# A change to a kernel

A Trainium2 kernel in Tile for eight cores. Each change is traced through the code before it is run; then its result is given, and at the end why.

## The inputs

From the reference program:

~~~python
D_MODEL = 1024
BATCH = 1
SEQ = 512
DEPTH = 1
D_MIX = D_MODEL
HEAD_DIM = 64
D_RWKV = D_MIX // 2
D_NSA = D_MIX - D_RWKV
RWKV_HEADS = D_RWKV // HEAD_DIM
NSA_Q_HEADS = D_NSA // HEAD_DIM
NSA_KV_HEADS = 2
NSA_GROUP = NSA_Q_HEADS // NSA_KV_HEADS
D_KV = NSA_KV_HEADS * HEAD_DIM
LORA_W = 64
LORA_A = 64
LORA_G = 128
RWKV_SIZES = (D_RWKV, D_RWKV, D_RWKV, LORA_W, LORA_A, LORA_G)
N_RWKV_COLS = sum(RWKV_SIZES)
CMP_BLOCK = 32
CMP_STRIDE = 16
CMP_HIDDEN = 256
SEL_BLOCK = 64
SEL_TOPK = 16
WINDOW = 512
Q_BLOCK = 128
NSA_SIZES = (D_NSA, D_KV, D_KV, D_KV, D_KV, D_KV, D_KV, 3 * NSA_Q_HEADS)
N_NSA_COLS = sum(NSA_SIZES)
N_IN = N_RWKV_COLS + N_NSA_COLS
D_FF = -(-8 * D_MODEL // (3 * 256)) * 256
NORM_EPS = 1e-6
GN_EPS = 64e-5
NEG = -1e30
BIG = 1e30
kernel_name = 'hybrid_rwkv7_nsa_block'
~~~

The reference program's inputs, by name, type and shape, before any split over the cores:

~~~text
x: bfloat16 [1, 512, 1024]
norm1_g: bfloat16 [1, 1024]
w_in: bfloat16 [1, 1024, 3096]
mu_shift: bfloat16 [1, 1792]
rwkv_w0: bfloat16 [1, 512]
rwkv_w2: bfloat16 [1, 64, 512]
rwkv_a0: bfloat16 [1, 512]
rwkv_a2: bfloat16 [1, 64, 512]
rwkv_g2: bfloat16 [1, 128, 512]
rwkv_k_k: bfloat16 [1, 512]
rwkv_k_a: bfloat16 [1, 512]
rwkv_r_k: bfloat16 [1, 8, 64]
rwkv_lnx_w: bfloat16 [1, 512]
rwkv_lnx_b: bfloat16 [1, 512]
nsa_pe_k: bfloat16 [1, 32, 64]
nsa_pe_v: bfloat16 [1, 32, 64]
nsa_cmp_k_w1: bfloat16 [1, 2048, 256]
nsa_cmp_k_w2: bfloat16 [1, 256, 64]
nsa_cmp_v_w1: bfloat16 [1, 2048, 256]
nsa_cmp_v_w2: bfloat16 [1, 256, 64]
w_out: bfloat16 [1, 1024, 1024]
norm2_g: bfloat16 [1, 1024]
ffn_w_gate: bfloat16 [1, 1024, 2816]
ffn_w_up: bfloat16 [1, 1024, 2816]
ffn_w_down: bfloat16 [1, 2816, 1024]
norm_f_g: bfloat16 [1024]
~~~

## The kernel

This version passes the check below. Parts that the changes do not touch are left out, as marked.

~~~python
import ml_dtypes
import numpy as np
import concourse.bass as bass
import concourse.tile as tile
from concourse import mybir
BF = mybir.dt.bfloat16
F32 = mybir.dt.float32
I32 = mybir.dt.int32
A = mybir.ActivationFunctionType
O = mybir.AluOpType
AX = mybir.AxisListType
GROUPS = [list(range(8))]
ALL = ("core_a", "core_b", "hbm")
NEG = -1e30
CUT = 240
LW = -float(np.exp(-0.5))
def input_shard_spec():
    return {
        "rwkv_w0": (None, ALL),
        "rwkv_w2": (None, None, ALL),
        "rwkv_a0": (None, ALL),
        "rwkv_a2": (None, None, ALL),
# ... lines 23 to 34 left out
K_ID, K_ID2, K_LA, K_L8, K_U8, K_O8, K_O16, K_O32, K_IND = 0, 128, 192, 320, 384, 448, 512, 576, 640
K_CM = 642
K_N = 707
# ... lines 38 to 54 left out
def core_table():
    t = np.zeros((8, 128, 2), np.float32)
    for c in range(8):
        t[c, :, 0] = 2.0 ** -(c + 1.0)
        t[c, 64 * (c % 2) : 64 * (c % 2) + 64, 1] = 1.0
    return t
def kernel(tc, ins, outs):
# ... lines 62 to 69 left out
    ):
        k = Kern()
        k.tc, k.nc, k.ins, k.outs = tc, tc.nc, ins, outs
        k.W, k.C, k.P, k.R, k.PA, k.PB, k.PO = W, C, P, R, PA, PB, PO
        k.hall = P.tile([128, 8, 31], BF, name="hall")
        k.gall = P.tile([128, 8, 396], BF, name="gall")
# ... lines 76 to 78 left out
        k.evr = P.tile([128, 8, 128], BF, name="evr")[:]
        k.gsg = P.tile([128, 8, 64], BF, name="gsg")
        k.fat = P.tile([128, 8, 520], BF, name="fat")
        k.fa = [k.fat[:, :, 0:CUT], k.fat[:, :, CUT:512]]
        k.fs = P.tile([128, 8, 8], F32, name="fs")[:]
        k.xt = P.tile([128, 4, 1024], BF, name="xt")
# ... lines 85 to 88 left out
class Kern:
    def psa(self, name, shape=(128, 512), dt=F32):
        return self.PA.tile(list(shape), dt, tag="a", name=name)
    def psb(self, name, shape=(128, 512), dt=F32):
        return self.PB.tile(list(shape), dt, tag="b", name=name)
    def xv(self, c0, n):
        return self.xt[:].rearrange("p a b -> p (a b)")[:, c0 : c0 + n]
    def pso(self, name, shape=(128, 512), dt=F32):
        return self.PO.tile(list(shape), dt, tag="o", name=name)
    def run(self):
        nc = self.nc
        self.V, self.S, self.G, self.T = nc.vector, nc.scalar, nc.gpsimd, nc.tensor
        self.ldq = []
        self.loads()
        E = mybir.EngineType
        with self.tc.manual_schedule(engines={E.PE, E.DVE, E.Activation, E.Pool}):
            self.stage_a()
            self.inc_n = None
            rw, ns = self.rwkv(), self.nsa()
            done = False
            for n in rw:
                for _ in range(n or 0):
                    if not done:
                        done = next(ns, "end") == "end"
            for _ in ns:
                pass
            self.tail()
    def a2a(self, i, dst, src):
        return self.cc.remote_dma_broadcast_einops(dst, src, remote_sem=self.cc.sems[i], rearrange="R p S f -> S p R f")
    def gather(self, i, dst, src):
        return self.cc.remote_dma_broadcast_einops(dst, src, remote_sem=self.cc.sems[i], repeat="R p c -> S p R c")
    def wait(self, i, inc, dst):
        self.cc.wait_inc(self.cc.sems[i], inc, acquire=[dst])
    def loads(self):
        nc, ins, W, C, P = self.nc, self.ins, self.W, self.C, self.P
        V, S, G, T = self.V, self.S, self.G, self.T
# ... lines 125 to 127 left out
        self.ones = C.tile([128, 512], BF, name="ones")
        V.memset(self.ones[:], 1.0)
        tl = C.tile([128, 1], F32, name="tl")
        V.memset(tl[:], 0.0)
        self.act(tl[:], tl[:], A.Tanh)
        ct = nc.inline_tensor(const_table(), name="const_tab")
# ... lines 134 to 136 left out
        self.ct = C.tile([128, K_N], BF, name="ct")
        S.dma_start(out=self.ct[:], in_=ct[:, :])
        g1r = self.g1r = C.tile([8, 128], BF, name="g1r")
        S.dma_start(out=g1r[:], in_=ins["norm1_g"][0, :].rearrange("(k p) -> k p", p=128))
        rows = self.rows = C.tile([32, 128], BF, name="rows")
        V.memset(rows[:], 0.0)
        r3 = rows[:].rearrange("r (a b) -> r a b", a=2)
        lora2 = self.lora2 = W.tile([128, 2, 64], BF, name="lora2")
        pid_s = nc.sync.partition_id()
        self.pid_v = nc.vector.partition_id()
        self.wr = W.tile([128, 8, 3, 64], BF, name="wr")
        self.wl = W.tile([128, 8, 256], BF, name="wl")
        mrkv = mu[0, 0:1536].rearrange("(i h c) -> i h c", i=3, h=8)[:, bass.ds(pid_s, 1), :]
        sy.dma_start(out=r3[0:3], in_=mrkv.to_broadcast([3, 2, 64]))
        for i, nm in ((7, "rwkv_w0"), (8, "rwkv_a0"), (9, "rwkv_k_k"), (10, "rwkv_k_a")):
# ... lines 152 to 156 left out
        pid_g = self.pid_g = nc.gpsimd.partition_id()
        G.dma_start(out=r3[3:5], in_=mu[0, 1536:1664].rearrange("(i o c) -> i o c", i=2, o=1).to_broadcast([2, 2, 64]))
        for h in range(2):
            hs = slice(64 * h, 64 * h + 64)
            G.dma_start(out=lora2[hs, 0, :], in_=ins["rwkv_w2"][0])
        G.dma_start(out=r3[11:12], in_=ins["rwkv_r_k"][0, 0:1, :].unsqueeze(1).to_broadcast([1, 2, 64]))
        G.dma_start(out=rows[5:6, :], in_=mu[0:1, 1664:1792])
        G.dma_start(out=rows[16:24, :], in_=ins["norm2_g"][0, :].rearrange("(k p) -> k p", p=128))
        for h in range(2):
            hs = slice(64 * h, 64 * h + 64)
            G.dma_start(out=lora2[hs, 1, :], in_=ins["rwkv_a2"][0])
        self.core = C.tile([128, 2], F32, name="core")
        G.dma_start(out=self.core[:], in_=kt[bass.ds(pid_g, 1), :, :].rearrange("a p o -> (a p) o"))
        self.g2w = W.tile([128, 64], BF, name="g2w")
        G.dma_start(out=self.g2w[:], in_=ins["rwkv_g2"][0])
        self.per = C.tile([32, 128], BF, name="per")
        G.dma_start(out=self.per[:, 0:64], in_=ins["nsa_pe_k"][0])
        G.dma_start(out=self.per[:, 64:128], in_=ins["nsa_pe_v"][0])
        self.lnx = C.tile([128, 2, 64], BF, name="lnx")
        G.dma_start(out=self.lnx[:, 0], in_=ins["rwkv_lnx_w"][0, :].partition_broadcast(128))
        G.dma_start(out=self.lnx[:, 1], in_=ins["rwkv_lnx_b"][0, :].partition_broadcast(128))
        wn = self.wn = W.tile([128, 8, 516], BF, name="wn")
        gk = pid_s // 4
        for slot, src in enumerate((0, 1, 2, 4, 3, 5)):
            self.ld(wn[:, :, 64 + 64 * slot : 128 + 64 * slot], wv[:, :, bass.ds(gk * 64 + (2304 + 128 * src), 64)])
        self.ld(wn[:, :, 448:460], wv[:, :, bass.ds(gk * 12 + 3072, 12)])
        self.ld(self.wr[:, :, 2, :], wv[:, :, bass.ds(pid_s * 64 + 1024, 64)])
        self.ld(wn[:, :, 0:64], wv[:, :, bass.ds(pid_s * 64 + 1792, 64)])
        self.ld(self.wl[:, :, 128:256], wv[:, :, 1664:1792])
        w1 = self.w1 = W.tile([128, 32, 64], BF, name="w1")
        self.ld(w1[0:64], ins["nsa_cmp_k_w1"][0].rearrange("(l d) h -> d l h", d=64))
        self.ld(w1[64:128], ins["nsa_cmp_v_w1"][0].rearrange("(l d) h -> d l h", d=64))
        w2c = self.w2c = W.tile([128, 4, 64], BF, name="w2c")
        self.ld(w2c[0:64], ins["nsa_cmp_k_w2"][0].rearrange("(c p) d -> p c d", p=64))
        self.ld(w2c[64:128], ins["nsa_cmp_v_w2"][0].rearrange("(c p) d -> p c d", p=64))
        xres = self.xres = P.tile([128, 1024], BF, name="xres")
        xg = x[0].rearrange("(h c t) d -> h c t d", h=2, c=4)
        for h in range(2):
            self.ld(
                xres[64 * h : 64 * h + 64, :],
                xg[h, bass.ds(pid_s // 2, 1)].rearrange("a t d -> (a t) d"),
            )
        self.gf = C.tile([128, 128], BF, name="gf")
        gfv = ins["norm_f_g"][:]
        for c0, f, o in ((0, 80, 0), (640, 48, 80)):
            src = gfv[c0 : c0 + 8 * f].rearrange("(r f) -> r f", r=8)[bass.ds(pid_s, 1), :]
            self.ld(self.gf[:, o : o + f], src.rearrange("a f -> (a f)").partition_broadcast(128))
        self.wo = W.tile([128, 8, 1024], BF, name="wo")
        wov = ins["w_out"][0].rearrange("(k p) c -> p k c", p=128)
        for k in (4, 5, 6, 7, 0, 1, 2, 3):
            self.ld(self.wo[:, k], wov[:, k])
        self.wg = W.tile([128, 8, 1408], BF, name="wg")
        self.wu = W.tile([128, 8, 1408], BF, name="wu")
        for k in range(8):
            for t, nm in ((self.wg, "ffn_w_gate"), (self.wu, "ffn_w_up")):
                self.ld(t[:, k], ins[nm][0, 128 * k : 128 * k + 128, :])
        self.rst = C.tile([128, 4, 64], F32, name="rst")
        V.memset(self.rst[:], 1.0)
        V.memset(self.rst[:, :, 0:1], 0.0)
        self.Pd = P.tile([128, 4, 66], F32, name="Pd")
        V.memset(self.Pd[:, :, 0:2], 1.0)
        self.ident = self.ct[:, K_ID : K_ID + 128]
        self.ident2 = self.ct[:, K_ID2 : K_ID2 + 64]
        self.ib = C.tile([128, 512], F32, name="ib")
        G.iota(self.ib[:], pattern=[[-1, 512]], base=384, channel_multiplier=1, allow_small_or_imprecise_dtypes=True)
        self.ic = C.tile([128, 4, 31], F32, name="ic")
        G.iota(self.ic[:], pattern=[[128, 4], [-16, 31]], base=-31, channel_multiplier=1, allow_small_or_imprecise_dtypes=True)
        self.anyok = C.tile([128, 4], F32, name="anyok")
        G.memset(self.anyok[:], 1.0)
        G.affine_select(self.anyok[:], self.anyok[:], pattern=[[128, 4]], compare_op=O.is_ge, fill=0.0, base=-31, channel_multiplier=1)
        slope = self.core[:, 0:1]
        G.tensor_scalar(self.ib[:], self.ib[:], slope, None, O.mult)
        G.affine_select(self.ib[:], self.ib[:], pattern=[[-1, 512]], compare_op=O.is_ge, fill=-NEG, base=384, channel_multiplier=1)
        G.tensor_scalar(self.ic[:], self.ic[:], slope, None, O.mult)
        G.affine_select(self.ic[:], self.ic[:], pattern=[[128, 4], [-16, 31]], compare_op=O.is_ge, fill=-NEG, base=-31, channel_multiplier=1)
    WARM = 14
    DEPTH = 3
    def ld(self, out, in_, after=None):
        b = self.nc.sync.dma_start(out=out, in_=in_)
        q = self.ldq
        first = after or (q[-self.DEPTH] if len(q) >= self.DEPTH else None)
        if first is not None:
            self.tc.add_manual_dep(
                b.ins, first.name, mybir.DependencyInfo(mybir.DependencyClass.Sync, mybir.DependencyReason.DATA), reason="load pace"
            )
        q.append(b.ins)
    def load_down(self, after):
        W, sy = self.W, self.nc.sync
        wdv = self.ins["ffn_w_down"][0].rearrange("(k p) c -> p k c", p=128)
        parts = [(5, None), (4, "wn"), (2, "w1")]
        self.wd = []
        k0 = 0
        for i, (n, tag) in enumerate(parts):
            t = W.tile([128, n, 1024], BF, name=f"wd{i}", tag=tag or f"wd{i}")
            for q in range(n):
                self.ld(t[:, q], wdv[:, k0 + q, :], after if i == 0 and q < self.DEPTH else None)
                self.wd.append(t[:, q])
            k0 += n
    def act(self, out, in_, func, **kw):
        return self.S.activation(out, in_, func, **kw)
    def rsqrt_steps(self, dst, src, shape, name):
        V, R = self.V, self.R
        hx = R.tile(shape, F32, name=f"hx_{name}")
        t = R.tile(shape, F32, name=f"nt_{name}")
        y0 = R.tile(shape, I32, name=f"y0_{name}")
        y1 = R.tile(shape, F32, name=f"y1_{name}")
        V.tensor_scalar(y0[:], src.bitcast(I32), -0.5, 1597463007.0, O.mult, O.add)
        V.tensor_scalar(hx[:], src, -0.5, None, O.mult)
        y = y0[:].bitcast(F32)
        yield 0
# ... lines 267 to 274 left out
    def rsqrt(self, *args):
        for _ in self.rsqrt_steps(*args):
            pass
    def rsqrt_cols(self, pairs):
        V, R = self.V, self.R
        n = len(pairs)
        def cols(nm, dt=F32):
            return [R.tile([128, 1], dt, name=f"{nm}_{i}") for i in range(n)]
        x, hx, y0, t, y1, y2 = cols("cx"), cols("chx"), cols("cy0", I32), cols("ct"), cols("cy1"), cols("cy2")
        for i, (a, b) in enumerate(pairs):
            if b is None:
                V.tensor_scalar(x[i][:], a, 1024e-6, None, O.add)
            else:
                V.tensor_scalar(x[i][:], a, b, 1024e-6, O.add, O.add)
        for i in range(n):
# ... lines 290 to 300 left out
    def stage_a(self):
        P, R, C = self.P, self.R, self.C
        V, S, G, T = self.V, self.S, self.G, self.T
# ... lines 304 to 307 left out
        def warm(n):
            for _ in range(n):
                T.matmul(wp[:], self.ones[:, 0:128], self.ones[:], start=True, stop=True)
# ... lines 311 to 314 left out
        g1c = C.tile([128, 8], F32, name="g1c")
        xt = self.xt
        ssq = P.tile([128, 4], F32, name="ssq")
        ssx = P.tile([128, 1], F32, name="ssx")
        def sq_a(i, n, acc):
            j = R.tile([128, 1024], BF, name="junk", tag="sb0")
            act(j[:, 0:n], xt[:, i, 0:n], A.Square, accum_out=acc)
        def sq_v(i, n, acc):
            j = R.tile([128, 1024], BF, name="junk", tag="sb1")
            V.tensor_tensor_reduce(j[:, n:], xt[:, i, n:], xt[:, i, n:], 1.0, 0.0, O.mult, O.add, acc)
# ... lines 325 to 332 left out
        rstd = P.tile([128, 4], F32, name="rstd1")
        self.rsqrt(rstd[:], ssq[:], [128, 4], "n1")
        dgs = []
        for i in range(4):
            dg = P.tile([128, 128], BF, name=f"diag{i}")
# ... lines 338 to 357 left out
        us = self.us = P.tile([128, 8, 128], BF, name="us")
        V.tensor_copy(us[:], uT[:, :, bass.ds((self.pid_v % 4) * 128 + 8, 128)])
        ug = self.ug = P.tile([128, 8, 65], BF, name="ug")
# ... lines 361 to 363 left out
        cs = self.cs = C.tile([128, 32], F32, name="cs")
        V.tensor_copy(cs[:], cp[:, 0:32])
        om = self.om = C.tile([128, 12], F32, name="om")
        V.tensor_scalar(om[:], cs[:, 0:12], -1.0, 1.0, O.mult, O.add)
        hw = self.hw = C.tile([128, 4], F32, name="hw")
        V.tensor_scalar(hw[:], cs[:, 7:11], 0.5, None, O.mult)
        c0 = self.c0 = C.tile([128, 1], F32, name="c0")
        V.tensor_scalar(c0[:], cs[:, 10:11], -0.5, 1.0, O.mult, O.add)
        self.rkb = C.tile([128, 1], BF, name="rkb")
        V.tensor_copy(self.rkb[:], cp[:, 11:12])
    def proj(self, name, lw):
        t = self.psa(name)
        for k in range(8):
            for half in range(2):
                self.T.matmul(
                    t[64 * half : 64 * half + 64, 0:257],
                    lw(k),
                    self.uT[:, k, 7 + 256 * half : 264 + 256 * half],
                    start=(k == 0),
                    stop=(k == 7),
                )
        return t
    def shift(self, pt, i, dt, name):
        tt = self.R.tile([128, 256], F32, name="sh")
        self.act(tt[:], pt[:, 0:256], A.Copy, scale=self.cs[:, i : i + 1])
        o = self.P.tile([128, 256], dt, name=name)
        self.V.scalar_tensor_tensor(o[:], pt[:, 1:257], self.om[:, i : i + 1], tt[:], O.mult, O.add)
        return o
    def shift_full(self, pt, i, dt, name, eng=None):
        tt = self.R.tile([128, 513], F32, name="shf", tag="sb1")
        (eng or self.V).memset(tt[:, 0:1], 0.0)
        self.act(tt[:, 1:513], pt[:], A.Copy, scale=self.cs[:, i : i + 1])
        o = self.P.tile([128, 512], dt, name=name)
        self.V.scalar_tensor_tensor(o[:], pt[:], self.om[:, i : i + 1], tt[:, 0:512], O.mult, O.add)
        return o
    def heat(self, tile, n, cols=512):
        for _ in range(n):
            self.T.matmul(tile[:, 0:cols], self.ones[:, 0:128], self.ones[:, 0:cols], start=True, stop=True)
    def hc(self, fn):
        for c in range(4):
            for h in range(2):
                fn(slice(64 * h, 64 * h + 64), h, c)
    def rwkv(self):
        P, R, C = self.P, self.R, self.C
        V, S, G, T = self.V, self.S, self.G, self.T
        act, cs, hw = self.act, self.cs, self.hw
        wr, wl, ct = self.wr, self.wl, self.ct
        def v4(t):
            return t[:].rearrange("p (c t) -> p c t", c=4)
        def t256(name, dt=F32):
            return P.tile([128, 256], dt, name=name)
# ... lines 415 to 421 left out
        sp = self.psa("sp", (128, 2, 2))
# ... lines 423 to 426 left out
        s4 = R.tile([128, 4], F32, name="s4")
        V.tensor_scalar(s4[:], sp[:].rearrange("p j h -> p (j h)"), 1e-24, None, O.max)
        rn = R.tile([128, 4], F32, name="rn")
        self.rsqrt(rn[:], s4[:], [128, 4], "kk")
        rnx = P.tile([128, 2, 2, 64], BF, name="rnx")
# ... lines 432 to 465 left out
        AR = P.tile([128, 4, 2, 64], BF, name="AR")
# ... lines 467 to 484 left out
        PC = Pd[:, :, 65:66]
        N8 = P.tile([128, 4, 64], BF, name="N8")
        G1 = P.tile([128, 4, 3, 64], BF, name="G1")
        G2 = P.tile([128, 4, 2, 64], BF, name="G2")
        def mk(c0, n=64):
            return ct[:, c0 : c0 + n].unsqueeze(1).to_broadcast([128, 4, n])
        n8t = P.tile([128, 4, 64], BF, name="n8t")
        V.tensor_tensor(N8[:], p3[:], mk(K_L8), O.mult)
        V.tensor_tensor(n8t[:], p1[:, :, 0:64], mk(K_U8), O.mult)
        p1_ = P.tile([128, 4, 64], BF, name="p1_")
        p1t = P.tile([128, 4, 64], BF, name="p1t")
# ... lines 496 to 498 left out
        def qmm(name, g, l, r, add=None, n=64):
            t = self.psa(name, (128, 2, n))
            for h in range(2):
                hs = slice(64 * h, 64 * h + 64)
                if add is not None:
                    T.matmul(t[hs], self.ident2[hs, :], add[hs, 2 * g : 2 * g + 2], start=True, stop=False)
                for c in range(2):
                    T.matmul(t[hs, c], l[hs, 2 * g + c], r[hs, 2 * g + c], start=(add is None), stop=(add is None or c == 1))
            return t
        def evv(dst, g, t):
            V.tensor_copy(dst[:, 2 * g : 2 * g + 2], t[:])
        def evs(dst, g, t):
            act(dst[:, 2 * g : 2 * g + 2], t[:], A.Copy)
        def t4(name):
            return P.tile([128, 4, 64], BF, name=name)
# ... lines 514 to 553 left out
        dPC = P.tile([128, 4, 64], F32, name="dPC")
        G.tensor_tensor(dPC[:], mk(K_ID2), PC.to_broadcast([128, 4, 64]), O.mult)
        yield 2
        nat = P.tile([128, 3, 4, 64], BF, name="nat")
        for lv in range(3):
            y = t4(f"y{lv}")
            for g in range(2):
                a = qmm("yp", g, lofs[lv], t_)
                (evv if g == 0 else evs)(y, g, a)
            if lv == 0:
                vc_ps = self.psa("vcp", (128, 4, 65))
                self.hc(lambda hs, h, c: T.matmul(vc_ps[hs, c, :], v_[hs, 64 * c : 64 * c + 64], ct[hs, K_CM : K_CM + 65], start=True, stop=True))
                nt_ps = self.psa("natp", (128, 4, 64), BF)
                self.hc(lambda hs, h, c: T.transpose(nt_ps[hs, c, :], AR[hs, c, 0, :], self.ident2[hs, :]))
                act(nat[:, 0], vc_ps[:, :, 0:64], A.Copy)
                vm = P.tile([128, 4], F32, name="vm")
                act(vm[:], vc_ps[:, :, 64], A.Copy)
                act(nat[:, 1], nt_ps[:], A.Copy)
                V.tensor_tensor(G2[:].rearrange("p c q t -> p c (q t)"), p2[:], mk(K_LA, 128), O.mult)
            if lv == 1:
                nt_ps = self.psa("natp", (128, 2, 4, 64), BF)
                for i, f in enumerate((bh, kh)):
                    self.hc(lambda hs, h, c: T.transpose(nt_ps[hs, i, c, :], f[hs, 64 * c : 64 * c + 64], self.ident2[hs, :]))
                V.tensor_copy(G1[:, :, 2, :], nt_ps[:, 0])
                act(nat[:, 2], nt_ps[:, 1], A.Copy)
            yield 2
            nt = t4(f"t{lv}")
            ntt = t4(f"tt{lv}") if lv < 2 else None
            for g in range(2):
                b = qmm("tp_", g, tt, y, t_)
                if lv < 2:
                    c = qmm("ttp_", g, y, tt, tt)
                    evs(ntt, g, c)
                    evv(nt, g, b)
                else:
                    (evv if g == 0 else evs)(nt, g, b)
            t_, tt = nt, ntt
            if lv == 1:
                lvp = self.psa("lvp", (128, 4, 64))
                self.hc(lambda hs, h, c: T.matmul(lvp[hs, c, :], G2[hs, c, 0, :], nat[hs, 0, c, :], start=True, stop=True))
                LV = t4("LV")
                act(LV[:], lvp[:], A.Copy)
            yield 2
        FZ = P.tile([128, 4, 2, 64], BF, name="FZ")
        for g in range(2):
            fz = self.psa("fz", (128, 2, 128))
            for c in range(2):
                for h in range(2):
                    hs = slice(64 * h, 64 * h + 64)
                    T.matmul(fz[hs, c], t_[hs, 2 * g + c], G1[hs, 2 * g + c, 1:3].rearrange("p q t -> p (q t)"), start=True, stop=True)
            dst = FZ[:, 2 * g : 2 * g + 2].rearrange("p c q t -> p c (q t)")
            if g == 0:
                V.tensor_copy(dst, fz[:])
            else:
                act(dst, fz[:], A.Copy)
        yield 1
        qT, MT = t4("qT"), t4("MT")
        for g in range(2):
            cm = self.psa("cm", (128, 2, 2, 64))
            for c in range(2):
                for h in range(2):
                    hs = slice(64 * h, 64 * h + 64)
                    T.matmul(cm[hs, c].rearrange("p q t -> p (q t)"), nat[hs, 1, 2 * g + c], FZ[hs, 2 * g + c].rearrange("p q t -> p (q t)"), start=True, stop=True)
            gs_ = slice(2 * g, 2 * g + 2)
            V.tensor_tensor(MT[:, gs_], cm[:, :, 1], dPC[:, gs_], O.add)
            V.tensor_tensor(qT[:, gs_], cm[:, :, 0], AR[:, gs_, 1], O.add)
        St = t4("St")
        yps = self.psa("yps", (128, 4, 64))
        def pre(g, stop):
            h, c = g // 4, g % 4
            hs = slice(64 * h, 64 * h + 64)
            h2 = slice(64 * ((g + 1) // 4), 64 * ((g + 1) // 4) + 64)
            sc = self.psa("sc", (128, 64))
            T.matmul(sc[h2, :], FZ[hs, c, 1], LV[hs, c], start=True, stop=False)
            T.matmul(sc[h2, :], nat[hs, 2, c], nat[hs, 0, c], start=False, stop=stop)
            return sc
        def yout(g):
            h, c = g // 4, g % 4
            hs = slice(64 * h, 64 * h + 64)
            o = yps[hs, c]
            T.matmul(o, FZ[hs, c, 0], LV[hs, c], start=True, stop=False)
            T.matmul(o, G2[hs, c, 1], nat[hs, 0, c], start=False, stop=(g == 0))
            if g > 0:
                T.matmul(o, qT[hs, c], St[hs, c], start=False, stop=True)
        gw, gb = self.gate(vm, rk, nat)
        sc = pre(0, True)
        bst = P.tile([128, 4, 6], F32, name="bst")
        mv = P.tile([128, 4, 2], F32, name="mv")
        yn = P.tile([128, 4, 64], F32, name="yn", tag="thw")
        yo = P.tile([128, 4, 64], BF, name="yo")
        for g in range(7):
            h, c = g // 4, g % 4
            hs = slice(64 * h, 64 * h + 64)
            h2 = slice(64 * ((g + 1) // 4), 64 * ((g + 1) // 4) + 64)
            if g > 0:
                T.matmul(sc[h2, :], MT[hs, c], St[hs, c], start=False, stop=True)
            V.tensor_copy(St[h2, (g + 1) % 4], sc[h2, :])
            if g < 6:
                sc = pre(g + 1, False)
            if g < 4:
                yout(g)
# ... lines 655 to 662 left out
        ve = R.tile([128, 4], F32, name="ve")
        V.tensor_scalar(ve[:], mv[:, :, 1], 64e-5, None, O.add)
        rs = R.tile([128, 4], F32, name="rs")
# ... lines 666 to 670 left out
        m5 = mine.rearrange("p (g two) t -> p g two t", two=2)
# ... lines 672 to 687 left out
    def gate_pre(self):
        P, V, R = self.P, self.V, self.R
        dg = self.psb("dg", (128, 65))
# ... lines 691 to 693 left out
        tt = P.tile([128, 65], F32, name="dgt")
        self.act(tt[:], dg[:], A.Copy, scale=self.cs[:, 5:6])
        d_ = P.tile([128, 64], F32, name="dg_")
# ... lines 697 to 699 left out
        sg = P.tile([128, 64], BF, name="sg")
        self.G.tensor_scalar(sg[:], d_[:], 0.5, 0.5, O.mult, O.add)
        self.inc_g = self.gather(7, self.gsg[:], sg[:])
    def gate(self, vm, rk, nat):
        P, V, G, T = self.P, self.V, self.G, self.T
# ... lines 705 to 713 left out
        bon = P.tile([128, 4], F32, name="bon")
        V.tensor_copy(bon[:], bp[:])
        gs = P.tile([128, 4, 64], F32, name="gs", tag="kP")
        self.act(gs[:], gp[:], A.Copy)
        gw = P.tile([128, 4, 64], F32, name="gw", tag="asig")
        gb = P.tile([128, 4, 64], F32, name="gb", tag="dw_")
        def bc(t):
            return t.unsqueeze(1).to_broadcast([128, 4, 64])
# ... lines 722 to 727 left out
    def nsa(self):
        P, R, C = self.P, self.R, self.C
        V, S, G, T = self.V, self.S, self.G, self.T
# ... lines 731 to 738 left out
        pay = P.tile([128, 396], BF, name="pay")
# ... lines 740 to 744 left out
        g12 = P.tile([128, 12], F32, name="g12")
        act(g12[:], t[:, 128:140], A.Tanh, scale=0.5)
        G.tensor_scalar(pay[:, 384:396], g12[:], 0.5, 0.5, O.mult, O.add)
        inc_k = self.gather(8, self.gall[:], pay[:])
        pp = self.pso("pp")
        T.matmul(pp[:, 0:32], self.per[:], self.ident[0:32, 0:32], start=True, stop=True)
        kc = P.tile([128, 16, 34], BF, name="kc")
        for i in range(2):
            act(kc[:, :, 33 * i], pp[:, 16 * i : 16 * i + 16], A.Copy)
        yield
        qp = self.psb("qp")
        for k in range(8):
            for d in range(2):
                T.matmul(qp[64 * d : 64 * d + 64], wn[:, k, 0:64], uT[:, k, 8:520], start=(k == 0), stop=(k == 7))
            if k == 5:
                self.wait(8, inc_k, self.gall[:])
                act(
                    kc[:, :, 1:33].rearrange("p l (r j) -> p r j l", r=4),
                    self.gall[:, bass.ds((self.pid_a // 4) * 4, 4), 0:128].rearrange("p r (j l) -> p r j l", l=16),
                    A.Copy,
                )
                mine4 = self.gall[:, bass.ds((self.pid_g // 4) * 4, 4), :]
                ksw, vn = P.tile([128, 512], BF, name="ksw"), P.tile([128, 4, 128], BF, name="vn")
                G.tensor_copy(ksw[:].rearrange("p (j t) -> p j t", j=4), mine4[:, :, 128:256])
                G.tensor_copy(vn[:], mine4[:, :, 256:384])
                gt = P.tile([128, 4, 3], F32, name="gt")
            if k in (1, 3, 5):
                yield
        yield
        qT2 = P.tile([128, 512], BF, name="qT2")
        act(qT2[:], qp[:], A.Copy, scale=-0.125)
        yield
        hid = self.pso("hid", (128, 2, 32))
        for l in range(32):
            for i in range(2):
                hs = slice(64 * i, 64 * i + 64)
                c0 = 2 * (l // 16)
                T.matmul(hid[hs, l // 16, :], w1[hs, l, :], kc[hs, l % 16, c0 : c0 + 32], start=(l % 16 == 0), stop=(l % 16 == 15))
            if l % 8 == 8 - 1:
                yield
        V.tensor_copy(gt[:], self.gall[:, bass.ds(half * 4, 4), bass.ds((pid_v % 4) * 3 + 384, 3)])
        hx = P.tile([128, 31], F32, name="hx")
        cb = P.tile([128, 2], F32, name="cb")
# ... lines 788 to 791 left out
        u = P.tile([128, 31], F32, name="gu")
        G.tensor_tensor(u[:], hx[:], hx[:], O.mult)
        G.tensor_scalar(u[:], u[:], 0.044715, 1.0, O.mult, O.add)
        G.tensor_tensor(u[:], u[:], hx[:], O.mult)
        hb = P.tile([128, 31], BF, name="hb")
        den = P.tile([128, 4, 3], F32, name="den")
        rd = P.tile([128, 4, 3], F32, name="rd")
        oT = self.pso("oT")
        for d in range(2):
            T.matmul(oT[64 * d : 64 * d + 64, :], self.ct[0:1, K_L8 : K_L8 + 64], self.ones[0:1, :], start=True, stop=False)
        units = [(qi, a) for qi in (3, 2, 1, 0) for a in range(2)]
        ex = {}
        def st_score(u):
            qi, a = u
            n = 128 * (qi + 1)
            r = slice(64 * a, 64 * a + 64)
            sp = self.psb("sps")
            pass
            T.matmul(sp[:, 0:n], qT2[r, 128 * qi : 128 * qi + 128], ksw[r, 0:n], start=True, stop=True)
            ex[u] = sp
        def st_max(u):
            qi, a = u
            n = 128 * (qi + 1)
            sp = ex[u]
            sb = R.tile([128, 512], F32, name=f"sb{a}")
            mx = R.tile([128, 1], F32, name=f"mx{a}")
            V.tensor_tensor_reduce(sb[:, 0:n], sp[:, 0:n], self.ib[:, 384 - 128 * qi : 512], 1.0, 3e38, O.add, O.min, mx[:])
            ex[u] = sb, mx
        def st_exp(u):
            qi, a = u
            n = 128 * (qi + 1)
            sb, mx = ex[u]
            pb = R.tile([128, 512], BF, name=f"pb{a}")
            act(pb[:, 0:n], sb[:, 0:n], A.Exp, scale=-1.0, bias=mx[:, 0:1], accum_out=den[:, qi, 1 + a : 2 + a])
            ex[u] = pb
        def st_dg(u):
            qi, a = u
            i = 1 + a
            V.reciprocal(rd[:, qi, i : i + 1], den[:, qi, i : i + 1])
            dg = P.tile([128, 128], BF, name="dgu", tag=f"diag{units.index(u) % 4}")
            G.tensor_scalar(dg[:], self.ident, rd[:, qi, i : i + 1], gt[:, qi, i : i + 1], O.mult, O.mult)
            ex[u] = ex[u], dg
        def st_tr(u):
            qi, a = u
            pb, dg = ex[u]
            pt = self.psa("ptp", (128, 4, 128), F32)
            for kj in range(qi + 1):
                T.matmul(pt[:, kj, :], pb[:, 128 * kj : 128 * kj + 128], dg[:], start=True, stop=True)
            ex[u] = pt
        def st_ev(u):
            qi, a = u
            pt = ex[u]
            ptb = R.tile([128, 4, 128], BF, name=f"ptb{a}")
            if a == 0:
                V.tensor_copy(ptb[:, 0 : qi + 1], pt[:, 0 : qi + 1])
            else:
                act(ptb[:, 0 : qi + 1], pt[:, 0 : qi + 1], A.Copy)
            ex[u] = ptb
        def st_av(u):
            qi, a = u
            for kj in range(qi + 1):
                for d in range(2):
                    last = u == units[-1] and kj == qi
                    T.matmul(oT[64 * d : 64 * d + 64, 128 * qi : 128 * qi + 128], vn[:, kj, 64 * a : 64 * a + 64], ex[u][:, kj, :], start=False, stop=last)
        def cmp_steps():
            act(u[:], u[:], A.Tanh, scale=float(np.sqrt(2.0 / np.pi)))
            G.tensor_scalar(u[:], u[:], 0.5, 0.5, O.mult, O.add)
            G.tensor_tensor(hb[:], u[:], hx[:], O.mult)
            inc_h = self.gather(0, self.hall[:], hb[:])
            yield
            yield
            yield
            self.wait(0, inc_h, self.hall[:])
            hg = P.tile([128, 4, 31], BF, name="hg")
            V.tensor_copy(hg[:], self.hall[:, bass.ds((pid_v // 4) * 4, 4), :])
            yield
            kv = self.psa("kcmp", (128, 2, 64))
            for s in range(4):
                T.matmul(kv[0:64, 0, 0:31], self.w2c[0:64, s, :], hg[0:64, s, :], start=(s == 0), stop=(s == 3))
            for s in range(4):
                T.matmul(kv[0:31, 1, :], hg[64:128, s, :], self.w2c[64:128, s, :], start=(s == 0), stop=(s == 3))
            kcT = P.tile([64, 32], BF, name="kcT")
            vc = P.tile([32, 64], BF, name="vc")
            yield
            V.tensor_copy(kcT[:, 0:31], kv[0:64, 0, 0:31])
            V.tensor_copy(vc[0:31, :], kv[0:31, 1, :])
            yield
            sc = self.psa("scp", (128, 4, 32))
            for qi in range(4):
                T.matmul(sc[:, qi, 0:31], qT2[0:64, 128 * qi : 128 * qi + 128], kcT[:, 0:31], start=True, stop=True)
            yield
            scs = P.tile([128, 4, 31], F32, name="scs")
            V.tensor_tensor(scs[:], sc[:, :, 0:31], self.ic[:], O.add)
            cmx = P.tile([128, 4], F32, name="cmx")
            V.tensor_reduce(cmx[:], scs[:], AX.X, O.min)
            V.tensor_tensor(scs[:], scs[:], cmx[:].unsqueeze(2).to_broadcast([128, 4, 31]), O.subtract)
            yield
            pc = P.tile([128, 4, 31], BF, name="pc")
            act(pc[:], scs[:], A.Exp, scale=-1.0)
            yield
            V.tensor_reduce(den[:, :, 0], pc[:], AX.X, O.add)
            V.reciprocal(rd[:, :, 0], den[:, :, 0])
            V.tensor_tensor(rd[:, :, 0], rd[:, :, 0], gt[:, :, 0], O.mult)
            V.tensor_tensor(rd[:, :, 0], rd[:, :, 0], self.anyok[:], O.mult)
            yield
            V.tensor_tensor(pc[:], pc[:], rd[:, :, 0:1].to_broadcast([128, 4, 31]), O.mult)
            yield
            tp = self.psa("pcp", (128, 4, 128), BF)
            for qi in range(4):
                T.transpose(tp[0:31, qi, :], pc[:, qi, :], self.ident)
            yield
            pct = P.tile([32, 4, 128], BF, name="pct")
            V.tensor_copy(pct[0:31], tp[0:31])
            yield
            for d in range(2):
                T.matmul(oT[64 * d : 64 * d + 64, :], vc[0:31, :], pct[0:31].rearrange("p q t -> p (q t)"), start=False, stop=False)
            yield
        mine = self.xv(1024, 1024).rearrange("p (r t) -> p r t", r=8)
        m5 = mine.rearrange("p (g two) (h t) -> p two h g t", two=2, h=2)
        def fin():
            for h in (1, 0):
                src = oT[:, 256 * h : 256 * h + 256].rearrange("p (g t) -> p g t", g=4).unsqueeze(1).to_broadcast([128, 2, 4, 64])
                act(m5[:, :, h], src, A.Copy, scale=self.core[:, 1:2])
        def at(f, i):
            if 0 <= i < 8:
                f(units[i])
        cmp_ = cmp_steps()
        for i in range(14):
            at(st_tr, i - 4)
            at(st_av, i - 6)
            at(st_score, i)
            at(st_dg, i - 3)
            at(st_max, i - 1)
            at(st_exp, i - 2)
            at(st_ev, i - 5)
            yield
            next(cmp_, 0)
            if i >= 6:
                yield
                next(cmp_, 0)
            yield
        for _ in cmp_:
            yield
        fin()
        self.inc_n = self.a2a(1, self.evn, mine)
        yield
    def arrived(self, i, inc, src, eng):
        self.wait(i, inc, src)
        e = self.P.tile([128, 4, 128], BF, name=f"e{i}", tag=("cum", "Pi")[i - 1])
        e4 = src.rearrange("p (i two) t -> p i two t", two=2)
        add = eng.tensor_tensor(e[:], e4[:, :, 0], e4[:, :, 1], O.add)
        if i == 2:
            self.load_down(add.ins)
        return e
    def out_proj(self, e, c0):
        T = self.T
        if c0 == 4:
            self.hp = [(self.psa(f"hp{i}"), c, w) for i, (c, w) in enumerate(((0, 512), (512, 256), (768, 256)))]
            gp0 = self.gp0 = self.psa("gp_", (128, 4, 128))
            self.heat(gp0[:].rearrange("p a b -> p (a b)"), 4)
            for hh in range(2):
                T.matmul(gp0[64 * hh : 64 * hh + 64].rearrange("p a b -> p (a b)"), self.ct[0:1, K_L8 : K_L8 + 64], self.ones[0:1, :], start=True, stop=False)
            for t, c, w in self.hp:
                T.matmul(t[:, 0:w], self.ident, self.xres[:, c : c + w], start=True, stop=False)
        for t, c, w in self.hp:
            for k in range(4):
                T.matmul(t[:, 0:w], e[:, k, :], self.wo[:, c0 + k, c : c + w], start=False, stop=(c0 == 0 and k == 3))
    def tail(self):
        P, R, C = self.P, self.R, self.C
        V, S, G, T = self.V, self.S, self.G, self.T
# ... lines 962 to 965 left out
        ss = P.tile([128, 2], F32, name="ss2")
        hb = P.tile([128, 1024], BF, name="hbf", tag="AR")
        j = R.tile([128, 1024], BF, name="junk", tag="sb0")
        u2T = P.tile([128, 8, 128], BF, name="u2T", tag="G1")
        cs = self.cs
        V.tensor_copy(hb[:, 0:512], hp[0][0][:])
        act(hb[:, 512:768], hp[1][0][:, 0:256], A.Copy)
        V.tensor_copy(hb[:, 768:1024], hp[2][0][:, 0:256])
        gp0 = self.gp0
        for hh in range(2):
            tp = self.psb("tp2", (128, 4, 128), BF)
            for k in range(4):
                kk = 4 * hh + k
                T.transpose(tp[:, k, :], hb[:, 128 * kk : 128 * kk + 128], self.ident)
            if hh:
                for k in range(4):
                    act(u2T[:, 4 + k, :], tp[:, k, :], A.Copy, scale=cs[:, 20 + k : 21 + k])
                continue
            V.tensor_tensor(
                u2T[:, 4 * hh : 4 * hh + 4, :], tp[:], cs[:, 16 + 4 * hh : 20 + 4 * hh].unsqueeze(2).to_broadcast([128, 4, 128]), O.mult
            )
        act(j[:, 0:512], hb[:, 0:512], A.Square, accum_out=ss[:, 0:1])
        act(j[:, 512:1024], hb[:, 512:1024], A.Square, accum_out=ss[:, 1:2])
        (r2,) = self.rsqrt_cols([(ss[:, 0:1], ss[:, 1:2])])
        rstd2 = P.tile([128, 1], F32, name="rstd2")
        V.tensor_scalar(rstd2[:], r2, 32.0, None, O.mult)
        dg = R.tile([128, 128], BF, name="diag0")
        V.tensor_scalar(dg[:], self.ident, rstd2[:, 0:1], None, O.mult)
        rb_ps = self.psb("rbp", (128, 128))
        rbc = P.tile([128, 128], F32, name="rbc")
        h_ = self.xv(0, 2048).bitcast(F32)
        for t, c, w in hp:
            act(h_[:, c : c + w], t[:, 0:w], A.Copy, scale=0.5)
        aT = P.tile([128, 11, 128], BF, name="aT")
        for f0 in range(0, 11, 4):
            nf = min(4, 11 - f0)
            gp_ = gp0 if f0 == 0 else self.psb("gp_", (128, 4, 128))
            up_ = self.psa("up_", (128, 4, 128))
            for dst, wt in ((gp_, self.wg), (up_, self.wu)):
# ... lines 1005 to 1014 left out
            th = R.tile([128, 4, 128], F32, name="th", tag="sb0")
            sl_ = R.tile([128, 4, 128], F32, name="sl_", tag="sb1")
# ... lines 1017 to 1022 left out
        ssf = P.tile([128, 8], F32, name="ssf")
        fin = P.tile([128, 512], BF, name="fin")
        def down(n):
            c0, f, pieces = parts[n]
            tx = P.tile([128, 8 * f], BF, name=f"tx{n}")
            for p0, w in pieces:
                dp = self.psa("dp")
                for k in range(11):
                    T.matmul(dp[:, 0:w], aT[:, k, :], self.wd[k][:, p0 : p0 + w], start=(k == 0), stop=(k == 10))
                V.scalar_tensor_tensor(tx[:, p0 - c0 : p0 - c0 + w], dp[:, 0:w], rstd2[:, 0:1], h_[:, p0 : p0 + w], O.mult, O.add)
            return self.a2a(3 + n, self.rx[n], tx[:].rearrange("p (s f) -> p s f", s=8))
        def summed(n):
# ... lines 1035 to 1037 left out
            ys = P.tile([128, 4, f], F32, name=f"ys{n}", tag=("AR", "k_")[n])
            V.tensor_tensor(ys[:], rx4[:, :, 0, :], rx4[:, :, 1, :], O.add)
            G.tensor_tensor(fin[:, 320 * n : 320 * n + 4 * f].rearrange("p (g f) -> p g f", g=4), ys[:], self.gf[:, 80 * n : 80 * n + f].unsqueeze(1).to_broadcast([128, 4, f]), O.mult)
            sq = [P.tile([128, 4, f], F32, name=f"sq{e}{n}", tag=t) for e, t in zip("va", ("sqv", "G1"))]
# ... lines 1042 to 1054 left out
        st2 = P.tile([128, 4], F32, name="st2")
        V.tensor_reduce(st2[:], self.fs.rearrange("p r (n g) -> p g r n", n=2), AX.XY, O.add)
        st = P.tile([128, 4], F32, name="st_f")
        V.tensor_scalar(st[:], st2[:], 1.0 / 1024, 1e-6, O.mult, O.add)
        rf = P.tile([128, 4], F32, name="rf")
# ... lines 1060 to 1073 left out
~~~

## The check

Each version is built for the chip and then run in the instruction-level simulator with its race detector on. The run must end, and the outputs must be finite and agree with the reference within bounds. A version can fail by a data race, a semaphore race, a deadlock, NaN or inf, wrong values, a read of memory that it has not written, or a refusal by the build. The simulator fills memory that was never written with NaN and refuses most reads of bytes that still belong to an earlier tile. Tile gives a tile its slot at its first write; tiles of one tag take their slots in the order in which the code first writes them, while other ready work may be reordered; a deadlock over slots is found when the kernel is built.

## Change 1, to the kernel above

~~~diff
--- before.py
+++ after.py
@@ -207,9 +207,8 @@
             self.ld(self.wo[:, k], wov[:, k])
         self.wg = W.tile([128, 8, 1408], BF, name="wg")
         self.wu = W.tile([128, 8, 1408], BF, name="wu")
-        for k in range(8):
-            for t, nm in ((self.wg, "ffn_w_gate"), (self.wu, "ffn_w_up")):
-                self.ld(t[:, k], ins[nm][0, 128 * k : 128 * k + 128, :])
+        self.load_up((0, 512))
+        self.load_up((512, 1024))
         self.rst = C.tile([128, 4, 64], F32, name="rst")
         V.memset(self.rst[:], 1.0)
         V.memset(self.rst[:, :, 0:1], 0.0)
@@ -240,7 +239,15 @@
                 b.ins, first.name, mybir.DependencyInfo(mybir.DependencyClass.Sync, mybir.DependencyReason.DATA), reason="load pace"
             )
         q.append(b.ins)
-    def load_down(self, after):
+    def load_up(self, cols, after=None):
+        c = slice(*cols)
+        n = 0
+        for t, nm in ((self.wg, "ffn_w_gate"), (self.wu, "ffn_w_up")):
+            src = self.ins[nm][0].rearrange("(k p) c -> p k c", p=128)
+            for k in range(0, 8, 2):
+                self.ld(t[:, k : k + 2, c], src[:, k : k + 2, c], after if n < self.DEPTH else None)
+                n += 1
+    def load_down(self):
         W, sy = self.W, self.nc.sync
         wdv = self.ins["ffn_w_down"][0].rearrange("(k p) c -> p k c", p=128)
         parts = [(5, None), (4, "wn"), (2, "w1")]
@@ -249,7 +256,7 @@
         for i, (n, tag) in enumerate(parts):
             t = W.tile([128, n, 1024], BF, name=f"wd{i}", tag=tag or f"wd{i}")
             for q in range(n):
-                self.ld(t[:, q], wdv[:, k0 + q, :], after if i == 0 and q < self.DEPTH else None)
+                self.ld(t[:, q], wdv[:, k0 + q, :])
                 self.wd.append(t[:, q])
             k0 += n
     def act(self, out, in_, func, **kw):
@@ -606,7 +613,6 @@
                 V.tensor_copy(dst, fz[:])
             else:
                 act(dst, fz[:], A.Copy)
-        yield 1
         qT, MT = t4("qT"), t4("MT")
         for g in range(2):
             cm = self.psa("cm", (128, 2, 2, 64))
@@ -796,63 +802,75 @@
         hb = P.tile([128, 31], BF, name="hb")
         den = P.tile([128, 4, 3], F32, name="den")
         rd = P.tile([128, 4, 3], F32, name="rd")
-        oT = self.pso("oT")
-        for d in range(2):
-            T.matmul(oT[64 * d : 64 * d + 64, :], self.ct[0:1, K_L8 : K_L8 + 64], self.ones[0:1, :], start=True, stop=False)
-        units = [(qi, a) for qi in (3, 2, 1, 0) for a in range(2)]
+        oT = {}
+        left = {1: 15, 0: 7}
+        def acc(h, c, lhs, rhs):
+            w = 128 if c is not None else 256
+            if h not in oT:
+                oT[h] = self.pso("oT") if h else self.psa("oTl")
+                for d in range(2):
+                    T.matmul(oT[h][64 * d : 64 * d + 64, 0:256], self.ct[0:1, K_L8 : K_L8 + 64], self.ones[0:1, 0:256], start=True, stop=False)
+            left[h] -= 1
+            for d in range(2):
+                T.matmul(oT[h][64 * d : 64 * d + 64, c or 0 : (c or 0) + w], lhs, rhs, start=False, stop=(left[h] == 0))
+        units = [[(3, 0)], [(3, 1)], [(2, 0)], [(2, 1)], [(1, 0), (1, 1)], [(0, 0), (0, 1)]]
         ex = {}
-        def st_score(u):
-            qi, a = u
-            n = 128 * (qi + 1)
-            r = slice(64 * a, 64 * a + 64)
+        def st_score(i, u):
             sp = self.psb("sps")
-            pass
-            T.matmul(sp[:, 0:n], qT2[r, 128 * qi : 128 * qi + 128], ksw[r, 0:n], start=True, stop=True)
-            ex[u] = sp
-        def st_max(u):
-            qi, a = u
-            n = 128 * (qi + 1)
-            sp = ex[u]
-            sb = R.tile([128, 512], F32, name=f"sb{a}")
-            mx = R.tile([128, 1], F32, name=f"mx{a}")
-            V.tensor_tensor_reduce(sb[:, 0:n], sp[:, 0:n], self.ib[:, 384 - 128 * qi : 512], 1.0, 3e38, O.add, O.min, mx[:])
-            ex[u] = sb, mx
-        def st_exp(u):
-            qi, a = u
-            n = 128 * (qi + 1)
-            sb, mx = ex[u]
-            pb = R.tile([128, 512], BF, name=f"pb{a}")
-            act(pb[:, 0:n], sb[:, 0:n], A.Exp, scale=-1.0, bias=mx[:, 0:1], accum_out=den[:, qi, 1 + a : 2 + a])
-            ex[u] = pb
-        def st_dg(u):
-            qi, a = u
-            i = 1 + a
-            V.reciprocal(rd[:, qi, i : i + 1], den[:, qi, i : i + 1])
-            dg = P.tile([128, 128], BF, name="dgu", tag=f"diag{units.index(u) % 4}")
-            G.tensor_scalar(dg[:], self.ident, rd[:, qi, i : i + 1], gt[:, qi, i : i + 1], O.mult, O.mult)
-            ex[u] = ex[u], dg
-        def st_tr(u):
-            qi, a = u
-            pb, dg = ex[u]
-            pt = self.psa("ptp", (128, 4, 128), F32)
-            for kj in range(qi + 1):
-                T.matmul(pt[:, kj, :], pb[:, 128 * kj : 128 * kj + 128], dg[:], start=True, stop=True)
-            ex[u] = pt
-        def st_ev(u):
-            qi, a = u
-            pt = ex[u]
-            ptb = R.tile([128, 4, 128], BF, name=f"ptb{a}")
-            if a == 0:
-                V.tensor_copy(ptb[:, 0 : qi + 1], pt[:, 0 : qi + 1])
+            n = 128 * (u[0][0] + 1)
+            for m, (qi, a) in enumerate(u):
+                r = slice(64 * a, 64 * a + 64)
+                T.matmul(sp[:, n * m : n * m + n], qT2[r, 128 * qi : 128 * qi + 128], ksw[r, 0:n], start=True, stop=True)
+            ex[i] = sp
+        def st_max(i, u):
+            sp = ex[i]
+            n = 128 * (u[0][0] + 1)
+            sb = R.tile([128, 512], F32, name=f"sb{i % 2}")
+            mx = R.tile([128, 2], F32, name=f"mx{i % 2}")
+            for m, (qi, a) in enumerate(u):
+                c = slice(n * m, n * m + n)
+                V.tensor_tensor_reduce(sb[:, c], sp[:, c], self.ib[:, 384 - 128 * qi : 512], 1.0, 3e38, O.add, O.min, mx[:, m : m + 1])
+            ex[i] = sb, mx
+        def st_exp(i, u):
+            sb, mx = ex[i]
+            n = 128 * (u[0][0] + 1)
+            pb = R.tile([128, 512], BF, name=f"pb{i % 2}")
+            for m, (qi, a) in enumerate(u):
+                c = slice(n * m, n * m + n)
+                act(pb[:, c], sb[:, c], A.Exp, scale=-1.0, bias=mx[:, m : m + 1], accum_out=den[:, qi, 1 + a : 2 + a])
+            ex[i] = pb
+        def st_dg(i, u):
+            qi, a = u[0]
+            b = slice(1 + a, 1 + a + len(u))
+            V.reciprocal(rd[:, qi, b], den[:, qi, b])
+            dgs = []
+            for m, (qi, a) in enumerate(u):
+                dg = P.tile([128, 128], BF, name="dgu", tag=f"diag{(2 * i + m) % 4}")
+                G.tensor_scalar(dg[:], self.ident, rd[:, qi, 1 + a : 2 + a], gt[:, qi, 1 + a : 2 + a], O.mult, O.mult)
+                dgs.append(dg)
+            ex[i] = ex[i], dgs
+        def st_tr(i, u):
+            pb, dgs = ex[i]
+            n = u[0][0] + 1
+            pt = self.psa("ptp", (128, 4, 128))
+            for m, dg in enumerate(dgs):
+                for kj in range(n):
+                    T.matmul(pt[:, n * m + kj, :], pb[:, 128 * (n * m + kj) : 128 * (n * m + kj) + 128], dg[:], start=True, stop=True)
+            ex[i] = pt
+        def st_ev(i, u):
+            pt = ex[i]
+            n = (u[0][0] + 1) * len(u)
+            ptb = R.tile([128, 4, 128], BF, name=f"ptb{i % 2}")
+            if i % 2 == 0:
+                V.tensor_copy(ptb[:, 0:n], pt[:, 0:n])
             else:
-                act(ptb[:, 0 : qi + 1], pt[:, 0 : qi + 1], A.Copy)
-            ex[u] = ptb
-        def st_av(u):
-            qi, a = u
-            for kj in range(qi + 1):
-                for d in range(2):
-                    last = u == units[-1] and kj == qi
-                    T.matmul(oT[64 * d : 64 * d + 64, 128 * qi : 128 * qi + 128], vn[:, kj, 64 * a : 64 * a + 64], ex[u][:, kj, :], start=False, stop=last)
+                act(ptb[:, 0:n], pt[:, 0:n], A.Copy)
+            ex[i] = ptb
+        def st_av(i, u):
+            n = u[0][0] + 1
+            for m, (qi, a) in enumerate(u):
+                for kj in range(n):
+                    acc(qi // 2, 128 * (qi % 2), vn[:, kj, 64 * a : 64 * a + 64], ex[i][:, n * m + kj, :])
         def cmp_steps():
             act(u[:], u[:], A.Tanh, scale=float(np.sqrt(2.0 / np.pi)))
             G.tensor_scalar(u[:], u[:], 0.5, 0.5, O.mult, O.add)
@@ -903,20 +921,20 @@
             pct = P.tile([32, 4, 128], BF, name="pct")
             V.tensor_copy(pct[0:31], tp[0:31])
             yield
-            for d in range(2):
-                T.matmul(oT[64 * d : 64 * d + 64, :], vc[0:31, :], pct[0:31].rearrange("p q t -> p (q t)"), start=False, stop=False)
+            for h in (1, 0):
+                acc(h, None, vc[0:31, :], pct[0:31, 2 * h : 2 * h + 2].rearrange("p q t -> p (q t)"))
             yield
         mine = self.xv(1024, 1024).rearrange("p (r t) -> p r t", r=8)
         m5 = mine.rearrange("p (g two) (h t) -> p two h g t", two=2, h=2)
-        def fin():
-            for h in (1, 0):
-                src = oT[:, 256 * h : 256 * h + 256].rearrange("p (g t) -> p g t", g=4).unsqueeze(1).to_broadcast([128, 2, 4, 64])
-                act(m5[:, :, h], src, A.Copy, scale=self.core[:, 1:2])
+        def fin(h):
+            src = oT[h][:, 0:256].rearrange("p (g t) -> p g t", g=4).unsqueeze(1).to_broadcast([128, 2, 4, 64])
+            act(m5[:, :, h], src, A.Copy, scale=self.core[:, 1:2])
         def at(f, i):
-            if 0 <= i < 8:
-                f(units[i])
+            if 0 <= i < len(units):
+                f(i, units[i])
         cmp_ = cmp_steps()
-        for i in range(14):
+        sent = False
+        for i in range(12):
             at(st_tr, i - 4)
             at(st_av, i - 6)
             at(st_score, i)
@@ -924,15 +942,20 @@
             at(st_max, i - 1)
             at(st_exp, i - 2)
             at(st_ev, i - 5)
+            if left[1] == 0 and not sent:
+                fin(1)
+                sent = True
             yield
             next(cmp_, 0)
-            if i >= 6:
+            if i >= 5:
                 yield
                 next(cmp_, 0)
             yield
         for _ in cmp_:
             yield
-        fin()
+        if not sent:
+            fin(1)
+        fin(0)
         self.inc_n = self.a2a(1, self.evn, mine)
         yield
     def arrived(self, i, inc, src, eng):
@@ -941,7 +964,8 @@
         e4 = src.rearrange("p (i two) t -> p i two t", two=2)
         add = eng.tensor_tensor(e[:], e4[:, :, 0], e4[:, :, 1], O.add)
         if i == 2:
-            self.load_down(add.ins)
+            self.load_up((1024, 1408), add.ins)
+            self.load_down()
         return e
     def out_proj(self, e, c0):
         T = self.T
~~~

### Trace

1. The hunks in the diff's order.
   - `loads`: sixteen loads of `wg`/`wu`, one per `k`, become `load_up((0, 512))` and `load_up((512, 1024))`.
   - New `load_up`: eight `ld` calls of two `k` rows each. `load_down` loses its `after` argument.
   - `rwkv`: one `yield 1` after `FZ` goes.
   - `nsa`: `oT` becomes a dict, `oT[1]` from tag "o" and `oT[0]` from tag "a", with counts `left`. Eight units become six, the last two holding both values of `a`.
   - Stages: `sps`, `sb`, `mx`, `pb`, `dgu`, `ptp` and `ptb` are indexed by `i`, and a double unit shares one tile.
   - `cmp_steps`: the compressed branch goes through `acc`. `fin` takes `h`. The loop runs 12 trips.
   - `arrived`: `load_up((1024, 1408), add.ins)` now precedes `load_down()`.

2. Weight coverage. Columns 0–511, 512–1023 and 1024–1407 make up 1408, and `range(0, 8, 2)` covers k = 0..7. Is the last part written before the gate matmuls read it? It is traced in `arrived(2)`. The returned `e` feeds `out_proj` with `c0 == 0`, whose `stop` closes `hp`, and `tail` copies `hp` into `hb` before the gate matmuls. The write therefore precedes the read in code, and Tile makes the wait.

3. Pacing. With `add.ins`, loads n = 0, 1, 2 hang on the add, and later ones on `q[-3]`. `load_down` then continues with `q[-3]`, which belongs to `load_up`. Every dependency points to an earlier instruction, so no cycle appears. The `wn` and `w1` slots still wait for their readers in `nsa`, all traced earlier.

4. Counts in `left`. For h = 1: units (3,0), (3,1) give 4 + 4, units (2,0), (2,1) give 3 + 3, and the compressed branch 1: 15. For h = 0: 2 + 2 + 1 + 1 + 1 = 7. Both match, so `stop` falls on the last matmul of each group. With c = 0, `c is not None` gives w = 128 and `c or 0` gives 0. With None, w = 256, matching the `pct` slice of two blocks.

5. When does the compressed `acc` run? It is the 14th segment of `cmp_steps`. Trips 0–4 give five calls and trips 5–8 two each, reaching 13, so the 14th is in trip 9. Before it, `st_av` of unit 3 in trip 9 leaves `left[1]` at 1, and the branch brings it to 0. `fin(1)` is traced in trip 10. Trips 10 and 11 run `st_av` for units 4 and 5, taking `left[0]` from 6 to 2 and then to 0. `fin(0)` follows the loop. Both reads come after their `stop`.

6. Accumulation bits. `oT[h]` is seeded over 0:256 with `start=True`, once per d on partitions 0–63 and 64–127. The Trainium skill's page on PSUM says `first_mm` clears bits per bank and written quadrant, so d = 1 does not clear d = 0. Later matmuls use `start=False` on columns whose bits are set. The two halves hold separate tiles, hence separate banks. This place is sound.

7. Slots of tag "a". `oT[0]` lives from trip 9 to `fin(0)`. After trip 9 it sits beside `ptp` of unit 5; trips 10 and 11 add no `ptp`. Earlier, in trip 8, `ptp` of unit 4 and `pcp` were also two live across yields. The size of `PA` and some `rwkv` yields are left out, so a slot deadlock cannot be computed. No printed line shows one.

8. Ring tags. `diag{(2 * i + m) % 4}`: units 0..3 give 0, 2, 0, 2, unit 4 gives 0 and 1, unit 5 gives 2 and 3. Unit 2 writes `diag0` in trip 5, after `st_tr` of unit 0 in trip 4. `pb0` of unit 2 is written in trip 4 behind that same `st_tr`. `ptb0` of unit 2 comes in trip 7, after `st_av` of unit 0 in trip 6. All consistent.

9. Double-unit shapes. Unit 4: n = 256, columns 0–255 and 256–511 of one `sps`. `ib[:, 256:512]` is 256 wide. `mx` has a column per m. `st_tr` uses blocks 0..3, and `st_av` reads `n * m + kj` with n = 2. Unit 5: n = 128, blocks 0 and 1. The values are right.

10. The two score matmuls of a double unit. For m = 0, `r = slice(0, 64)`; for m = 1, `r = slice(64, 128)`. Both have K = 64 and 128 stationary columns, so they occupy row tiles 0 and 64 of the array in one tiling mode. Both write all 128 partitions of the same `sp`, a 2 KiB tile and so one bank. Formerly each `a` had its own `psb` tile. Do disjoint columns suffice? The Trainium skill's PSUM page says different row tiles may not access one bank at the same time, that software must order them, and that two such writes from one tiling mode into one bank and quadrant raise a collision even at a few columns.

11. Does anything order the pair? The statements are adjacent: `T.matmul(sp[:, n * m : n * m + n], ...)` for m = 0, then m = 1, with no instruction between. `qT2` and `ksw` are long ready, so no wait falls between them. Both run on TensorE, where Tile gives queue order only. The skill's TensorE page has matmuls on different row groups overlap, starting about 4 ns apart, while N = 256 streams for over 100 ns. Nothing closes the question for unit 4 in trip 4 or unit 5 in trip 5.

12. A comparison with other shared tiles. `qmm`, `hid`, `fz` and `cm` pair row half h with output half h, so their quadrants differ. `kv` does use rows 0–63 and 64–127 into quadrant 0 of one bank, but with 64 and 31 stationary columns, which are different tile widths, while the measured collision concerns one tiling mode. It does not excuse the new pair, whose tiles have the same size.

13. Weighing. Loads, counts, bits, ring tags and shapes hold. The slot question for `oTl` stays open on unseen lines and is only possible. The unordered pair of row tiles writing one bank in `st_score` is present on every schedule, since the two matmuls always stand side by side. The forecast is a PSUM bank conflict between the two score matmuls of unit 4, reported as a race.

Verdict before the run: it fails with a data race (chance of passing: 23 in 100).

### Result

The version failed with a data race.

~~~text
concourse.bass_interp.WorkerRaceCondition: Worker process crashed during simulation: 1 (exit code 1), 2 (exit code 1), 3 (exit code 1), 4 (exit code 1), 5 (exit code 1), 6 (exit code 1), 7 (exit code 1), 8 (exit code 1)
Worker 1 raised bass_rust.PsumBankConflict: PSUM bank conflict (core 0): PE WRITE(sps_1057) and the earlier PE WRITE(sps_1057) both use PSUM bank 5, partitions 0-31, and nothing orders them: the earlier instruction is PE instruction #944 and engine PE is only synchronized with PE instructions through #888. PSUM collision: two Tensor Engine matmuls from different row tiles (stationary operands at SBUF partitions 0 and 64, tiling mode 64x128) write the same PSUM bank quadrant (partitions 0-127 and 0-127) without ordering. The PE array runs different row tiles of one tiling mode concurrently; on  [cut]
Prior Instruction I-1058 :  PE Matmult wait:S[DVE_88]>=92 out=[dt.float32@sps_1057_set:[[512, 128], [1, 256]]] in=[dt.bfloat16@ksw_619_set:[[512, 64], [1, 256]], dt.bfloat16@qT2_655_set+128:[[512, 64], [1, 128]]] start_tensor_calc=True stop_tensor_calc=True tile_size=(64, 128) tile_position=(0, 0) ldweights=False  layer=timed_kernel
Current Instruction I-1059 :  PE Matmult out=[dt.float32@sps_1057_set+256:[[512, 128], [1, 256]]] in=[dt.bfloat16@ksw_619_set+32768:[[512, 64], [1, 256]], dt.bfloat16@qT2_655_set+32896:[[512, 64], [1, 128]]] start_tensor_calc=True stop_tensor_calc=True tile_size=(64, 128) tile_position=(64, 0) ldweights=False  layer=timed_kernel
Prior Instruction Traceback:
File "kernel.py", line 88, in kernel
k.run()
File "kernel.py", line 112, in run
done = next(ns, "end") == "end"
File "kernel.py", line 940, in nsa
at(st_score, i)
File "kernel.py", line 934, in at
~~~

## Trying a fix

Steps 10 and 11 of the trace found this. I-1058 and I-1059 are the m = 0 and m = 1 score matmuls of unit 4: tile positions (0, 0) and (64, 0), tile size (64, 128), outputs at columns 0 and 256 of sps_1057, bank 5. Earlier PE instruction #944 lies beyond #888. Unit 5 repeats it.

~~~diff
--- before.py
+++ after.py
@@ -816,10 +816,12 @@
         units = [[(3, 0)], [(3, 1)], [(2, 0)], [(2, 1)], [(1, 0), (1, 1)], [(0, 0), (0, 1)]]
         ex = {}
+        def score(sp, u, m):
+            qi, a = u[m]
+            n = 128 * (qi + 1)
+            r = slice(64 * a, 64 * a + 64)
+            T.matmul(sp[:, n * m : n * m + n], qT2[r, 128 * qi : 128 * qi + 128], ksw[r, 0:n], start=True, stop=True)
         def st_score(i, u):
             sp = self.psb("sps")
-            n = 128 * (u[0][0] + 1)
-            for m, (qi, a) in enumerate(u):
-                r = slice(64 * a, 64 * a + 64)
-                T.matmul(sp[:, n * m : n * m + n], qT2[r, 128 * qi : 128 * qi + 128], ksw[r, 0:n], start=True, stop=True)
+            score(sp, u, 0)
             ex[i] = sp
         def st_max(i, u):
@@ -830,4 +832,6 @@
             for m, (qi, a) in enumerate(u):
                 c = slice(n * m, n * m + n)
+                if m:
+                    score(sp, u, m)
                 V.tensor_tensor_reduce(sb[:, c], sp[:, c], self.ib[:, 384 - 128 * qi : 512], 1.0, 3e38, O.add, O.min, mx[:, m : m + 1])
             ex[i] = sb, mx
~~~

The m = 1 matmul now follows the VectorE reduce of m = 0 on the same bank. That reduce waits for the first matmul, and Tile makes the second wait for the reduce, so the two row tiles are ordered. No tile is added, and the failing version had already passed the slot allocation at build. Clearing the bits leaves the data, and columns 0 to n are read already. What remains is a later fault that the early crash hid. Chance of passing: 84 in 100.

The patched version passed the check.

The run confirms that the wait through VectorE orders both pairs; the patched version was not run on a chip. The patch cures the fault on the shared tile and keeps the double units. It gives up the overlap of the m = 1 matmul with the m = 0 matmul, and issues it one trip later. Both hunks form one change, and the printed code shows no second place to mend.

## Why change 1 failed

The deciding rule is the PSUM rule that step 10 takes from the Trainium skill: row tiles of one tiling mode must not write one bank and quadrant unordered, and disjoint columns do not excuse them. Before the change each `a` took its own `psb` tile, so the two writes met in no bank. A chip would be harmed too: at four or more fp32 columns such writes raise error 1004, and at one or two they give silently wrong sums.

The trace in hindsight. The forecast was right, and steps 10 and 11 decided it.

Step 1 is false for `dgu`: a double unit does not share one tile there, since `st_dg` allocates one `dg` per `m`, as step 8 has it. Step 5 holds: 13 yields of `cmp_steps` stand before the `acc` calls, three of them in a row after the gather; trips 0–4 give five calls and trips 5–8 eight, so trip 9's first call reaches the 14th segment.

Step 7 rested on left-out lines, the size of `PA`; the failing version reached simulation, so it had been built with `oTl` in tag "a", which settles that doubt. The patched version adds no tile and passed with the same allocations. Step 12's account of why `kv` escapes is a guess from tile widths; no message tests it.

To carry over. When two matmuls that had separate PSUM tiles are packed into one, compare the start partitions of their stationary operands: different row tiles of one tiling mode must not write one bank quadrant unordered, even at disjoint columns.
